# A change to a kernel

A Trainium2 kernel in raw Bass. Each change is traced through the code before it is run; then its result is given, and at the end why.

## The inputs

From the reference program:

~~~python
D_MODEL = 1024
BATCH = 1
SEQ = 512
DEPTH = 1
CHUNK = 64
Q_BLOCK = 128
ATT_HEADS = 8
ATT_HEAD_DIM = 64
ATT_WIDTH = ATT_HEADS * ATT_HEAD_DIM
IDX_HEADS = 8
IDX_DIM = 64
TOPK_MAX = 256
REL_BUCKETS = 32
REL_MAX_DIST = 1024
CONV_CH = 512
CONV_WIDTH = 31
N_BRANCH = 2
PEER_HEADS = 8
N_KEYS = 128
N_EXPERTS = N_KEYS * N_KEYS
PEER_QDIM = 256
PEER_HALF = PEER_QDIM // 2
PEER_TOPK = 16
PEER_TOKEN_BLOCK = 128
PLE_DIM = 256
EPS = 1e-6
IN_WIDTHS = (ATT_WIDTH, ATT_WIDTH, ATT_WIDTH, IDX_HEADS * IDX_DIM, IDX_DIM, IDX_HEADS, 2 * CONV_CH, N_BRANCH * D_MODEL)
IN_TOTAL = 3 * ATT_WIDTH + IDX_HEADS * IDX_DIM + IDX_DIM + IDX_HEADS + 2 * CONV_CH + N_BRANCH * D_MODEL
CONV_WIDTH_2 = D_MODEL // 2
CONV_GROUPS = 8
CONV_K = 3
ATTN_HEADS = 8
HEAD_DIM = 64
ATTN_WIDTH = ATTN_HEADS * HEAD_DIM
FFN_HIDDEN = 2816
FFN_CONV_K = 3
IN_SPLITS = (CONV_WIDTH_2, CONV_WIDTH_2, CONV_WIDTH_2, ATTN_WIDTH, ATTN_WIDTH, ATTN_WIDTH, ATTN_HEADS, N_BRANCH * D_MODEL)
def setup_inputs(seed=0):
    out = dict(first_inputs(seed))
    for name, value in second_inputs(seed + 1).items():
        if name != "x":
            out[name + "_2"] = value
    return out
def setup_inputs(seed=0):
    import zlib
    import numpy as np
    out = dict(_drawn_inputs(seed))
    spreads = {}
    factors = {'rel_bias': 3.009,
     'b_gate': 5.193,
     'q_norm_g': 3.77,
     'k_norm_g': 3.953,
     'conv_ln_b': 3.051,
     'ple_norm_g': 5.215,
     'norm_mix_g_2': 3.365,
     'b_gate_2': 8.0,
     'norm_ffn_g_2': 16.644,
     'norm_f_g_2': 7.76,
     'b_f_2': 3.771}
    for name, (base, spread) in spreads.items():
        noise = np.random.default_rng([zlib.crc32(name.encode()), seed]).standard_normal(out[name].shape)
        drawn = base * np.exp(spread * noise) if base else spread * noise
        out[name] = __import__('jax').numpy.asarray(drawn.astype(out[name].dtype))
    for name, factor in factors.items():
        out[name] = (out[name] * factor).astype(out[name].dtype)
    return out
~~~

## The kernel

This version passes the check below. Parts that the changes do not touch are left out, as marked.

~~~python
import numpy as np
import concourse.bass as bass
from concourse import mybir
from contextlib import ExitStack
P = 128
S, D = 512, 1024
TB = S // P
KT = D // P
H, HD = 8, 64
TOPK = 128
CT = 4
TAPS = 31
PH, PK = 8, 16
NSEL = PH * PK
NEXP = 128
GT = 32
GV = NEXP // 4
UCUT = [20, 20, 20, 20]
ULAST = 8
FT = 22
EPS = 1e-6
MASKED = -1.0e30
TAKEN = -3.0e38
REL = 640
STREAM = [("qi", 4), ("q", 4), ("k", 4), ("v", 4), ("glu", 8), ("gates", 16), ("mix", 8), ("w_out", 8),
# ... lines 26 to 28 left out
FIRST = {}
NPANEL = 0
for _name, _n in STREAM:
    FIRST[_name] = NPANEL
    NPANEL += _n
RING = 4
RAW = 2
VEC = [("attn_g", 8), ("b_gate", 16), ("q_g", 1), ("k_g", 1), ("conv_w", CT * TAPS), ("conv_b", CT), ("ln_g", CT),
       ("ln_b", CT), ("ffn_g", 8), ("ple_g", 8), ("mix_g2", 8), ("b_gate2", 16), ("conv_mix_w", CT * 3),
       ("ffn_g2", 8), ("conv_ffn_w", 2 * FT * 3), ("norm_f_g", 8), ("b_f", 8 * TB)]
VCOL = {}
NVEC = 0
# ... lines 41 to 43 left out
def build(nc, xT_d, pT_d, panels_d, vecs_d, wki_d, wwi_d, wf_d, wpp_d, subk_d, relb_d, onehot_d, out_d):
# ... lines 45 to 47 left out
    ALU = mybir.AluOpType
    ACT = mybir.ActivationFunctionType
    AX = mybir.AxisListType
    ds = bass.ds
    ctx = ExitStack()
    with ctx:
        def sem(name):
            return ctx.enter_context(nc.semaphore(name))
        def sb(name, shape, dt=f32, stack=ctx):
            return stack.enter_context(nc.sbuf_tensor(name, shape, dt))
        bank = [ctx.enter_context(nc.psum_tensor(f"bank{i}", [P, 512], f32)) for i in range(8)]
        rel_tab_d = nc.dram_tensor("rel_tab", (H, REL), f32)
        gelu_d = nc.dram_tensor("gelu_d", (GV, P, 4, S), f32).ap()
        gates_d = nc.dram_tensor("gates_d", (S // GT, P, P, GT), f32).ap()
        xT = sb("xT", [P, KT, S])
        ring = sb("ring", [P, RAW, D])
# ... lines 64 to 69 left out
        sq = sb("sq", [P, 2, S])
        rt = sb("rt", [P, 2, S])
        rs = sb("rs", [P, S])
        ops = ExitStack()
        wH = sb("wH", [P, RING, D], f32r, stack=ops)
        wL = sb("wL", [P, RING, D], f32r, stack=ops)
        hH = sb("hH", [P, KT, S], f32r, stack=ops)
        hL = sb("hL", [P, KT, S], f32r, stack=ops)
        att = ExitStack()
        gates = sb("gates", [P, 16, S], stack=att)
        vtok = sb("vtok", [P, TB, 512], stack=att)
        oT = sb("oT", [P, CT, S], stack=att)
        lg = sb("lg", [P, 2, S], stack=att)
        pad = sb("pad", [P, CT, TAPS - 1 + S], stack=att)
        padf = pad[:, :, :].rearrange("p a b -> p (a b)")
        ex = padf[:, 0:2 * S].rearrange("p (a b) -> p a b", a=2)
        pT = padf[:, 2 * S:4 * S].rearrange("p (a b) -> p a b", a=2)
        nmax = sb("nmax", [P, 4], stack=att)
        esum = sb("esum", [P, 4], stack=att)
        rsum = sb("rsum", [P, 4], stack=att)
        one = ExitStack()
        qkiT = sb("qkiT", [P, 12, S], stack=one)
        kiT = sq[:, 1, :]
        bias = sb("bias", [P, H, S], stack=one)
        MOFF = [0, 128, 384, 768]
# ... lines 95 to 174 left out
        panel_done = sem("panel_done")
        out_free = sem("out_free")
        hi_ready, lo_ready = sem("hi_ready"), sem("lo_ready")
# ... lines 178 to 191 left out
        rsum_ready, prob_ready = sem("rsum_ready"), sem("prob_ready")
        tr_ready, pT_ready, pv_ready, pv_used = sem("tr_ready"), sem("pT_ready"), sem("pv_ready"), sem("pv_used")
        u_sig, br_ready, mixed_ready = sem("u_sig"), sem("br_ready"), sem("mixed_ready")
        cv = sem("cv")
        cm_ready, cx_ready, csq_ready, cvar_ready, csd_ready, cn_ready = (sem(n) for n in (
            "cm_ready", "cx_ready", "csq_ready", "cvar_ready", "csd_ready", "cn_ready"))
        sc_mm, sc_ready, sc_used = sem("sc_mm"), sem("sc_ready"), sem("sc_used")
        g_shift, g_exp = sem("g_shift"), sem("g_exp")
        keys_ready, keys_tr = sem("keys_ready"), sem("keys_tr")
        hot_ready, spread_mm, spread_copied = sem("hot_ready"), sem("spread_mm"), sem("spread_copied")
        spread_out = [sem(f"spread_out{b}") for b in range(2)]
        gelu_out = [sem(f"gelu_out{s}") for s in range(4)]
        pair_in = [sem(f"pair_in{b}") for b in range(2)]
# ... lines 205 to 223 left out
            def __init__(self, eng, s):
                self.eng, self.sem, self.n = eng, s, 0
            def __call__(self, ins):
                ins.then_inc(self.sem, 1)
                self.n = self.n + 1
                self.eng.wait_ge(self.sem, self.n)
        def V(name, i=0, n=1):
            return vec[:, ds(VCOL[name] + i, n)] if not isinstance(i, int) else vec[:, VCOL[name] + i:VCOL[name] + i + n]
        NORMS = ["attn_g", "ffn_g", "ple_g", "mix_g2", "ffn_g2", "norm_f_g"]
        UNITS = [(qb, h) for qb in range(TB) for h in range(H)]
# ... lines 234 to 249 left out
        def _(pool):
# ... lines 251 to 258 left out
            step(g.memset(mean_h[0:64, 0:64], 1.0 / HD))
            step(g.memset(mean_h[64:128, 64:128], 1.0 / HD))
            g.memset(mask[:, 0:P], 0.0)
            step(g.affine_select(out=ident[:, :], in_=ident[:, :], compare_op=ALU.not_equal, fill=1.0, base=0,
                                 pattern=[[-1, P]], channel_multiplier=1))
            g.memset(mask[0:64, 64:P], MASKED).then_inc(const_ready, 1)
            def probs(first):
                for i in range(len(UNITS)):
                    qb, h = UNITS[i]
                    n = P * (qb + 1)
                    pool.wait_ge(rsum_ready, first + i + 1)
                    g.tensor_scalar(ex[:, i % 2, 0:n], ex[:, i % 2, 0:n], rsum[:, i % 4:i % 4 + 1], None, ALU.mult)\
                     .then_inc(prob_ready, 1)
            npan = [0]
            def rests(m):
                n0 = npan[0]
                def rest(s, count):
                    pool.wait_ge(hi_ready, count)
                    g.tensor_tensor(wL[:, s, :], ring[:, s % RAW, :], wH[:, s, :].bitcast(f32), ALU.subtract).then_inc(lo_ready, 1)
                assert n0 % RING == 0
                if m >= RING:
                    with pool.Fori(0, m // RING) as i:
                        for s in range(RING):
                            rest(s, i * RING + (n0 + s + 1))
                for n in range(n0 + m // RING * RING, n0 + m):
                    rest(n % RING, n + 1)
                npan[0] += m
            rests(FIRST["mix"] + RING)
            probs(0)
            rests(FIRST["peer_q"] - npan[0])
            pool.wait_ge(x_ready, 1)
            step(g.iota(iota16[:, :], pattern=[[1, PK]], base=0, channel_multiplier=0,
                        allow_small_or_imprecise_dtypes=True))
            g.iota(iota[:, :], pattern=[[1, P]], base=0, channel_multiplier=0,
                   allow_small_or_imprecise_dtypes=True).then_inc(peer_free, 1)
            rests(FIRST["cc"] + RING - npan[0])
            pool.wait_ge(x_ready, 3)
            g.memset(tri[:, :, :], 1.0)
            g.memset(causal[:, :], 0.0)
            g.memset(zpad[:, :, 0:2], 0.0)
            step(g.memset(negsel[:, :, :], 0.0))
            g.affine_select(out=tri[:, :, :], in_=tri[:, :, :], compare_op=ALU.is_ge, fill=0.0, base=0,
                            pattern=[[-P, TB], [1, S]], channel_multiplier=-1)
            g.affine_select(out=causal[:, :], in_=causal[:, :], compare_op=ALU.is_ge, fill=MASKED, base=0,
                            pattern=[[-1, P]], channel_multiplier=1)
            g.affine_select(out=negsel[:, :, :], in_=negsel[:, :, :], compare_op=ALU.not_equal, fill=-1.0, base=0,
                            pattern=[[-1, H], [0, P]], channel_multiplier=1).then_inc(two_const, 1)
            rests(FIRST["mix2"] + RING - npan[0])
            probs(len(UNITS))
            rests(FIRST["up"] + RING - npan[0])
            pool.wait_ge(x_ready, 4)
            g.memset(uppad[:, :, 0:2], 0.0).then_inc(pads_ready, 1)
            rests(NPANEL - npan[0])
        @block.scalar
        def _(act_e):
# ... lines 314 to 326 left out
            def square(src):
                if nsq[0] >= 2:
                    act_e.wait_ge(sq_used, nsq[0] - 1)
                a.activation(sq[:, nsq[0] % 2, :], src, ACT.Square).then_inc(sq_ready, 1)
                nsq[0] += 1
            def root(ps):
                act_e.wait_ge(sq_used, due[nms[0]])
                if nms[0] >= 2:
                    act_e.wait_ge(rt_used, nms[0] - 1)
                a.activation(rt[:, nms[0] % 2, :], ps, ACT.Sqrt, bias=epsc[:, :]).then_inc(rt_ready, 1)
                nms[0] += 1
            def norm(k):
                act_e.wait_ge(x_ready, k) if k else act_e.wait_ge(x_in, 32)
                for c in range(KT):
                    square(xT[:, c, :])
                root(bank[4][:, :])
            def upper(s, loads, done):
                act_e.wait_ge(panel_in[s % RAW], loads)
                if done is not None:
                    act_e.wait_ge(panel_done, done)
                a.activation(wH[:, s, :], ring[:, s % RAW, :], ACT.Copy).then_inc(hi_ready, 1)
            nup = [0]
            def uppers(m):
                for n in range(nup[0], nup[0] + m):
                    upper(n % RING, 16 * (n // RAW + 1), n + 1 - RING if n >= RING else None)
                nup[0] += m
            def evac_loop(n_panels, emit, ahead=True):
                n0 = npan[0]
                if n0 and emit is not None:
                    act_e.wait_ge(out_free, n0)
                assert not ahead or nup[0] == n0 + RING
                with act_e.Fori(0, n_panels // RING) as i:
                    for s in range(RING):
                        if emit is not None:
                            act_e.wait_ge(panel_done, i * RING + (n0 + s + 1))
                            emit(i, s).then_inc(out_free, 1)
                        if ahead:
                            upper(s, i * 32 + 16 * ((n0 + RING + s) // RAW + 1), i * RING + (n0 + s + 1))
                npan[0] += n_panels
                if ahead:
                    nup[0] += n_panels
# ... lines 368 to 383 left out
            diag = bass.AP(tensor=rel_ap.tensor, offset=1, ap=[[1, P], [REL, H], [1, S]])
            a.dma_start(bias[:, :, :], diag).then_inc(rel_in, 16)
            for j in range(3 * H):
                n = P * (j // H + 2)
# ... lines 388 to 391 left out
            evac_loop(8, lambda i, s: a.activation(qkiT[:, ds(i * RING + (s + 4), 1), :], bank[s][:, :], ACT.Copy))
            uppers(RING)
            act_e.wait_ge(panel_done, npan[0] + 4)
            for tb in range(TB):
                a.activation(vtok[:, tb, :], bank[tb][:, :], ACT.Copy).then_inc(out_free, 1)
            npan[0] += 4
            def gate_loop(bname):
                evac_loop(16, lambda i, s: a.activation(gates[:, ds(i * RING + s, 1), :], bank[s][:, :], ACT.Sigmoid,
                                                        bias=V(bname, i * RING + s)))
            act_e.wait_ge(relu_used, 3 * H)
            for c in range(CT):
                act_e.wait_ge(panel_done, npan[0] + 2)
                if c >= 2:
                    act_e.wait_ge(out_free, npan[0] - 2)
                a.activation(lg[:, c % 2, :], bank[(2 * c + 1) % 4][:, :], ACT.Sigmoid).then_inc(u_sig, 1)
                npan[0] += 2
                uppers(2)
            for c in range(8):
                square(qkiT[:, 4 + c, :])
                if c >= 1:
                    root(bank[4 + (c - 1) % 2][:, :])
            root(bank[5][:, :])
            gate_loop("b_gate")
            def attend(first):
                for i in range(len(UNITS) + 1):
                    if i < len(UNITS):
                        n = P * (UNITS[i][0] + 1)
                        act_e.wait_ge(lg_done, first + i + 1)
                        if i >= 2:
                            act_e.wait_ge(tr_ready, first + i - 1)
                        a.activation(ex[:, i % 2, 0:n], lg[:, i % 2, 0:n], ACT.Exp, bias=nmax[:, i % 4:i % 4 + 1],
                                     accum_out=esum[:, i % 4:i % 4 + 1]).then_inc(ex_ready, 1)
                    if i >= 1:
                        j = i - 1
                        n = P * (UNITS[j][0] + 1)
                        act_e.wait_ge(tr_ready, first + j + 1)
                        if j >= 2:
                            act_e.wait_ge(pv_ready, first + j - 1)
                        a.activation(pT[:, j % 2, 0:n], bank[6 + j % 2][:, 0:n], ACT.Copy).then_inc(pT_ready, 1)
            attend(0)
            act_e.wait_ge(sq_used, nsq[0])
            for c in range(CT):
                act_e.wait_ge(cx_ready, c + 1)
                if c >= 2:
                    act_e.wait_ge(cvar_ready, c - 1)
                a.activation(sq[:, c % 2, :], ybr[:, c, :], ACT.Square).then_inc(csq_ready, 1)
            act_e.wait_ge(cvar_ready, CT)
            act_e.wait_ge(rt_used, nms[0])
            a.activation(rt[:, 0, :], bank[5][:, :], ACT.Sqrt, bias=epsc[:, :]).then_inc(csd_ready, 1)
            for c in range(CT):
                act_e.wait_ge(cn_ready, c + 1)
# ... lines 443 to 449 left out
            def score_copies(tb):
                for q4 in range(4):
                    act_e.wait_ge(sc_mm, tb * 4 + q4 + 1)
                    if tb >= 1 and q4 == 0:
                        act_e.wait_ge(sc_used, tb)
                    a.activation(sc[:, q4 // 2, (q4 % 2) * 512:(q4 % 2) * 512 + 512], bank[4 + q4 % 2][:, :], ACT.Copy)\
                     .then_inc(sc_ready, 1)
# ... lines 457 to 459 left out
                def body(i, first):
                    for s in range(RING):
                        act_e.wait_ge(panel_done, i * RING + (n0 + s + 1))
                        if not first:
                            act_e.wait_ge(gelu_out[s], i * 16 + 16 * (u0 // RING))
                        a.activation(gelu[s], bank[s][:, :], ACT.Gelu_apprx_tanh).then_inc(out_free, 1)
                        upper(s, i * 32 + 16 * ((n0 + RING + s) // RAW + 1), i * RING + (n0 + s + 1))
                        act_e.wait_ge(out_free, i * RING + (n0 + s + 1))
                        a.dma_start(gelu_d[ds(i + u0 // RING, 1), :, s, :].rearrange("a p n -> (a p) n"), gelu[s])\
                         .then_inc(gelu_out[s], 16)
# ... lines 470 to 476 left out
            def gate_exp(tb):
                act_e.wait_ge(g_shift, tb + 1)
                a.activation(gate[:, :], gate[:, :], ACT.Exp).then_inc(g_exp, 1)
# ... lines 480 to 500 left out
            def pair_load(grp, b):
                a.dma_start(gin[:, b, :, :], gelu_d[ds(grp, 1), :, :, :].rearrange("a p s n -> (a p) s n"))\
                 .then_inc(pair_in[b], 16)
                a.dma_start(din[:, b, :, :, :].rearrange("p g s t -> p g (s t)"),
                            gates_d.rearrange("g p k t -> p g (k t)")[:, :, ds(grp * (4 * GT), 4 * GT)])\
                 .then_inc(pair_in[b], 16)
# ... lines 507 to 514 left out
            def second_pass(i, more):
                for b in range(2):
                    for s in range(RING):
                        upper(s, i * 64 + 16 * ((n0 + 4 * b + RING + s) // RAW + 1), i * 8 + (n0 + 4 * b + s + 1))
                    if more:
                        act_e.wait_ge(wgt_ready, i * 8 + 4 * (b + 1))
                        pair_load(i * 2 + (2 + b), b)
# ... lines 522 to 548 left out
            step(a.activation(z[:, 1, :], z[:, 1, :], ACT.Exp, scale=-1.0))
            a.activation(z[:, 1, :], z[:, 1, :], ACT.Ln, bias=1.0).then_inc(sp_ready, 1)
            evac_loop(4, lambda i, s: a.activation(qk2T[:, ds(i * RING + s, 1), :], bank[s][:, :], ACT.Copy,
                                                   scale=HD ** -0.5))
            evac_loop(4, lambda i, s: a.activation(qk2T[:, ds(i * RING + (s + 4), 1), :], bank[s][:, :], ACT.Copy))
            uppers(RING)
            act_e.wait_ge(panel_done, npan[0] + 4)
            for tb in range(TB):
                a.activation(vtok[:, tb, :], bank[tb][:, :], ACT.Copy).then_inc(out_free, 1)
            npan[0] += 4
            act_e.wait_ge(fT_mm, 1)
            a.activation(fT[:, :], bank[5][0:H, :], ACT.Copy).then_inc(fT_ready, 1)
            for h in range(H):
                act_e.wait_ge(nfk_mm, h + 1)
                a.activation(nfk[:, h, :], bank[6 + h % 2][:, :], ACT.Copy).then_inc(nfk_ready, 1)
            gate_loop("b_gate2")
            attend(len(UNITS))
            evac_loop(8 + 8, None)
            act_e.wait_ge(x_ready, 4)
            for c in range(KT):
                square(xT[:, c, :])
            root(bank[4][:, :])
            act_e.wait_ge(pads_ready, 1)
            n0 = npan[0]
            act_e.wait_ge(out_free, n0)
            def up_step(i, first):
                for s in range(RING):
                    act_e.wait_ge(panel_done, i * RING + (n0 + s + 1))
                    if not first:
                        act_e.wait_ge(up_conv, i * RING + (s + 1 - RING))
                    a.activation(uppad[:, s, 2:S + 2], bank[s][:, :], ACT.Copy).then_inc(out_free, 1)
                    upper(s, i * 32 + 16 * ((n0 + RING + s) // RAW + 1), i * RING + (n0 + s + 1))
                for s in (0, 2):
                    act_e.wait_ge(up_conv, i * RING + (s + 1))
                    a.activation(upc[s], upc[s], ACT.Silu).then_inc(up_silu, 1)
# ... lines 584 to 595 left out
        def _(pe):
# ... lines 597 to 599 left out
            def mm3(bk, w_hi, w_lo, x_hi, x_lo, start, stop, **kw):
                mm(bk, w_hi, x_hi, start=start, stop=False, **kw)
                mm(bk, w_hi, x_lo, start=False, stop=False, **kw)
                return mm(bk, w_lo, x_hi, start=False, stop=stop, **kw)
            def sum_square(bk, weights, first, last):
                pe.wait_ge(sq_ready, nsq[0] + 1)
                mm(bk, weights[:, :], sq[:, nsq[0] % 2, :], start=first, stop=last).then_inc(sq_used, 1)
                nsq[0] += 1
            def norm():
                for c in range(KT):
                    sum_square(bank[4][:, :], mean_d, c == 0, c == KT - 1)
            def gemm_loop(n_panels):
                n0 = npan[0]
                def body(i):
                    for s in range(RING):
                        if n0:
                            pe.wait_ge(out_free, i * RING + (n0 + s + 1 - RING))
                        pe.wait_ge(lo_ready, i * RING + (n0 + s + 1))
                        for kt in range(KT):
                            k = slice(kt * P, (kt + 1) * P)
                            last = mm3(bank[s][:, :], wH[:, s, k], wL[:, s, k], hH[:, kt, :], hL[:, kt, :],
                                       kt == 0, kt == KT - 1)
                        last.then_inc(panel_done, 1)
                if n_panels == RING:
                    body(0)
                else:
                    with pe.Fori(0, n_panels // RING) as i:
                        body(i)
                npan[0] += n_panels
# ... lines 629 to 641 left out
            def mix(a_hi, a_lo, b_hi, b_lo):
                n0 = npan[0]
                for n in range(8):
                    s = n % RING
                    pe.wait_ge(out_free, n0 if n < 2 else n0 + n - 1)
                    pe.wait_ge(lo_ready, n0 + n + 1)
                    for kt in range(KT):
                        hi, lo = (a_hi, a_lo) if kt < CT else (b_hi, b_lo)
                        k, c = slice(kt * P, (kt + 1) * P), kt % CT
                        last = mm3(bank[2 * (n % 2) + kt // CT][:, :], wH[:, s, k], wL[:, s, k],
                                   hi[:, c, :], lo[:, c, :], c == 0, c == CT - 1)
                    last.then_inc(panel_done, 1)
                npan[0] += 8
            def attend(qT, q0, k0, first):
                m = len(UNITS)
                for i in range(m + 2):
                    if i < m:
                        qb, h = UNITS[i]
                        n, r = P * (qb + 1), 64 * (h % 2)
                        if first + i >= 2:
                            pe.wait_ge(lg_done, first + i - 1)
                        mm(bank[4 + i % 2][:, 0:n], qT[r:r + 64, q0 + h // 2, qb * P:(qb + 1) * P],
                           qT[r:r + 64, k0 + h // 2, 0:n], start=True, stop=True).then_inc(lg_ready, 1)
                    if 1 <= i <= m:
                        j = i - 1
                        qb, h = UNITS[j]
                        pe.wait_ge(prob_ready, first + j + 1)
                        if first + j >= 2:
                            pe.wait_ge(pT_ready, first + j - 1)
                        for c in range(qb + 1):
                            last = nc.tensor.transpose(bank[6 + j % 2][:, c * P:(c + 1) * P],
                                                       ex[:, j % 2, c * P:(c + 1) * P], ident[:, :])
                        last.then_inc(tr_ready, 1)
                    if i >= 2:
                        j = i - 2
                        qb, h = UNITS[j]
                        pe.wait_ge(pT_ready, first + j + 1)
                        if first + j >= 2:
                            pe.wait_ge(pv_used, first + j - 1)
                        for c in range(qb + 1):
                            last = mm(bank[j % 2][:, 0:P], vtok[:, c, (h // 2) * P:(h // 2 + 1) * P],
                                      pT[:, j % 2, c * P:(c + 1) * P], start=(c == 0), stop=(c == qb))
                        last.then_inc(pv_ready, 1)
            pe.wait_ge(small_in, 80)
            for j in range(2):
                last = mm(bank[6 + j][0:H, 0:320], relb[:, :], onehot[:, j * 320:(j + 1) * 320], start=True, stop=True)
            last.then_inc(rel_ready, 1)
            pe.wait_ge(const_ready, 1)
            norm()
            pe.wait_ge(h_ready, 1)
# ... lines 692 to 715 left out
            gemm_loop(8)
            pe.wait_ge(relu_ready, 3 * H)
            for c in range(8):
                if c >= 2:
                    pe.wait_ge(rt_ready, c)
                sum_square(bank[4 + c % 2][:, :], mean_h, True, True)
            gemm_loop(16)
            pe.wait_ge(qk_ready, 8)
            pe.wait_ge(out_free, npan[0])
            attend(qkiT, 4, 8, 0)
            pe.wait_ge(cv, CT * TAPS)
            for c in range(CT):
                last = mm(bank[4][:, :], mean_c[:, :], ybr[:, c, :], start=(c == 0), stop=(c == CT - 1))
            last.then_inc(cm_ready, 1)
            for c in range(CT):
                pe.wait_ge(csq_ready, c + 1)
                mm(bank[5][:, :], mean_c[:, :], sq[:, c % 2, :], start=(c == 0), stop=(c == CT - 1)).then_inc(cvar_ready, 1)
            pe.wait_ge(br_split, 1)
            mix(oH, oL, yH, yL)
# ... lines 735 to 741 left out
            def key_scores(tb):
                for q4 in range(4):
                    if tb * 4 + q4 >= 2:
                        pe.wait_ge(sc_ready, tb * 4 + q4 - 1)
                    for c in range(4):
                        hc = q4 * 4 + c
                        last = mm(bank[4 + q4 % 2][:, c * P:(c + 1) * P], qpT[:, hc, tb * P:(tb + 1) * P],
                                  subk[:, hc, :], start=True, stop=True)
                    last.then_inc(sc_mm, 1)
# ... lines 751 to 756 left out
                def tokens(i, first):
                    for b in range(2):
                        for u in range(4 * b, 4 * b + 4):
                            pe.wait_ge(hot_ready, i * 8 + (t0 + u + 1))
                            if not first and u == 4 * b:
                                pe.wait_ge(spread_copied, i * 2 + (t0 // 4 + b - 1))
                            mm(bank[6 + b][:, (u % 4) * P:(u % 4 + 1) * P], hot2[:, u, :], hot1[:, u, :],
                               start=True, stop=True).then_inc(spread_mm, 1)
# ... lines 765 to 778 left out
            def experts(i, edge):
                for s in range(RING):
                    pe.wait_ge(lo_ready, i * RING + (n0 + s + 1))
                    pe.wait_ge(wgt_ready, i * RING + (s + 1))
                    for nt in range(KT):
                        k = slice(nt * P, (nt + 1) * P)
                        last = mm3(bank[nt][:, :], wH[:, s, k], wL[:, s, k], wgtH[:, s, :], wgtL[:, s, :],
                                   edge == "first" and s == 0, edge == "last" and s == RING - 1, skip_group_check=True)
                    last.then_inc(panel_done, 1)
# ... lines 788 to 831 left out
            last.then_inc(fT_mm, 1)
            pe.wait_ge(fT_ready, 2)
            for h in range(H):
                if h >= 2:
                    pe.wait_ge(nfk_ready, h - 1)
                mm(bank[6 + h % 2][:, :], negsel[:, h, :], fT[:, :], start=True, stop=True).then_inc(nfk_mm, 1)
            gemm_loop(16)
            pe.wait_ge(nfk_ready, H)
            pe.wait_ge(out_free, npan[0])
            attend(qk2T, 0, 4, len(UNITS))
            pe.wait_ge(br_split, 2)
            mix(yH, yL, oH, oL)
            pe.wait_ge(mixed_ready, 2)
# ... lines 845 to 850 left out
            pe.wait_ge(act_ready, FT)
            def down(s, count, hi, lo, first, last_tile):
                pe.wait_ge(lo_ready, count)
                for nt in range(KT):
                    k = slice(nt * P, (nt + 1) * P)
                    last = mm3(bank[nt][:, :], wH[:, s, k], wL[:, s, k], hi, lo, first, last_tile,
                               skip_group_check=True)
                last.then_inc(panel_done, 1)
# ... lines 859 to 868 left out
        def _(dve):
# ... lines 870 to 873 left out
            def split(hi, lo, x):
                step(v.tensor_copy(hi, x))
                return v.tensor_tensor(lo, x, hi.bitcast(f32), ALU.subtract)
            def norm_rs():
                dve.wait_ge(rt_ready, nrt[0] + 1)
                v.reciprocal(rs[:, :], rt[:, nrt[0] % 2, :]).then_inc(rt_used, 1)
                nrt[0] += 1
                dve.wait_ge(rt_used, nrt[0])
            def norm(k):
                norm_rs()
                for c in range(KT):
                    if k == 5:
                        last = v.scalar_tensor_tensor(xT[:, c, :], xT[:, c, :], V(NORMS[k], c), rs[:, :],
                                                      ALU.mult, ALU.mult)
                    else:
                        step(v.scalar_tensor_tensor(sq[:, c % 2, :], xT[:, c, :], V(NORMS[k], c), rs[:, :],
                                                    ALU.mult, ALU.mult))
                        last = split(hH[:, c, :], hL[:, c, :], sq[:, c % 2, :])
                return last
            def mix_evac():
                for n in range(8):
                    dve.wait_ge(panel_done, npan[0] + 1)
                    step(v.tensor_tensor(rs[:, :], bank[2 * (n % 2) + 1][:, :], gates[:, 8 + n, :], ALU.mult))
                    m = sq[:, n % 2, :]
                    v.tensor_tensor(m, bank[2 * (n % 2)][:, :], gates[:, n, :], ALU.mult).then_inc(out_free, 1)
                    npan[0] += 1
                    dve.wait_ge(out_free, npan[0])
                    step(v.tensor_tensor(m, m, rs[:, :], ALU.add))
                    step(split(hH[:, n, :], hL[:, n, :], m))
                dve.sem_inc(mixed_ready, 1)
            def add_to_x():
                n0 = npan[0]
                with dve.Fori(0, KT // RING) as i:
                    for s in range(RING):
                        dve.wait_ge(panel_done, i * RING + (n0 + s + 1))
                        x = xT[:, ds(i * RING + s, 1), :]
                        v.tensor_tensor(x, x, bank[s][:, :].rearrange("p (a n) -> p a n", a=1), ALU.add)\
                         .then_inc(out_free, 1)
                npan[0] += KT
                dve.wait_ge(out_free, npan[0])
                dve.sem_inc(x_ready, 1)
            def attend(first, logits):
                m = len(UNITS)
                for i in range(m + 2):
                    if i < m:
                        qb, h = UNITS[i]
                        n = P * (qb + 1)
                        dve.wait_ge(lg_ready, first + i + 1)
                        if i >= 2:
                            dve.wait_ge(ex_ready, first + i - 1)
                        logits(i, qb, h, n)
                    if 1 <= i <= m:
                        j = i - 1
                        dve.wait_ge(ex_ready, first + j + 1)
                        if first + j >= 4:
                            dve.wait_ge(prob_ready, first + j - 3)
                        v.reciprocal(rsum[:, j % 4:j % 4 + 1], esum[:, j % 4:j % 4 + 1]).then_inc(rsum_ready, 1)
                    if i >= 2:
                        j = i - 2
                        qb, h = UNITS[j]
                        r = 64 * (h % 2)
                        dve.wait_ge(pv_ready, first + j + 1)
                        v.tensor_copy(oT[r:r + 64, h // 2, qb * P:(qb + 1) * P], bank[j % 2][r:r + 64, 0:P])\
                         .then_inc(pv_used, 1)
# ... lines 938 to 975 left out
            for c in range(8):
                norm_rs()
                dve.wait_ge(out_free, 12)
                step(v.scalar_tensor_tensor(qkiT[:, 4 + c, :], qkiT[:, 4 + c, :], V("q_g" if c < 4 else "k_g"), rs[:, :],
                                            ALU.mult, ALU.mult))
                dve.sem_inc(qk_ready, 1)
            dve.wait_ge(out_free, FIRST["gates"])
            dve.wait_ge(const_ready, 1)
            for k in range(TAPS):
                for c in range(CT):
                    w = V("conv_w", c * TAPS + k)
                    src = upad[:, c, k:k + S]
                    if k == 0:
                        v.tensor_scalar(ybr[:, c, :], src, w, V("conv_b", c), ALU.mult, ALU.add).then_inc(cv, 1)
                    else:
                        dve.wait_ge(cv, (k - 1) * CT + c + 1)
                        v.scalar_tensor_tensor(ybr[:, c, :], src, w, ybr[:, c, :], ALU.mult, ALU.add).then_inc(cv, 1)
            dve.wait_ge(rel_in, 16)
            dve.wait_ge(const_ready, 1)
            def logits_one(i, qb, h, n):
                step(v.scalar_tensor_tensor(lg[:, i % 2, 0:n], bank[4 + i % 2][:, 0:n], HD ** -0.5,
                                            bias[:, h, 0:n][:, ::-1], ALU.mult, ALU.add))
                step(v.tensor_tensor(lg[:, i % 2, 0:n], lg[:, i % 2, 0:n], mask[:, MOFF[qb]:MOFF[qb] + n], ALU.add))
                v.tensor_reduce(nmax[:, i % 4:i % 4 + 1], lg[:, i % 2, 0:n], axis=AX.X, op=ALU.max, negate=True)\
                 .then_inc(lg_done, 1)
            attend(0, logits_one)
            dve.wait_ge(cm_ready, 1)
            for c in range(CT):
                v.tensor_tensor(ybr[:, c, :], ybr[:, c, :], bank[4][:, :], ALU.subtract).then_inc(cx_ready, 1)
            dve.wait_ge(csd_ready, 1)
            step(v.reciprocal(rs[:, :], rt[:, 0, :]))
            for c in range(CT):
                v.tensor_tensor(ybr[:, c, :], ybr[:, c, :], rs[:, :], ALU.mult).then_inc(cn_ready, 1)
            dve.wait_ge(br_ready, CT)
            dve.wait_ge(pv_used, len(UNITS))
            step(split(yH[:, :, :], yL[:, :, :], ybr))
            step(split(oH[:, :, :], oL[:, :, :], oT[:, :, :]))
            dve.sem_inc(br_split, 1)
            mix_evac()
            add_to_x()
            norm(1).then_inc(h_ready, 1)
            npan[0] += 16
            dve.wait_ge(peer_free, 1)
            def route(tb):
                for hc in range(16):
# ... lines 1021 to 1065 left out
                def tokens(i, first):
                    for b in range(2):
                        if not first:
                            dve.wait_ge(spread_mm, i * 8 + (t0 + 4 * b - 4))
                        v.tensor_tensor(hot2[:, 4 * b:4 * b + 4, :], iota[:, :].unsqueeze(1).to_broadcast([P, 4, P]),
                                        chosen[:, 2, ds(i * 8 + 4 * b, 4)].unsqueeze(2).to_broadcast([P, 4, P]),
                                        ALU.is_equal)
                        for u in range(4 * b, 4 * b + 4):
                            v.tensor_scalar(hot1[:, u, :], iota[:, :], chosen[:, 1, ds(i * 8 + u, 1)],
                                            chosen[:, 0, ds(i * 8 + u, 1)], ALU.is_equal, ALU.mult).then_inc(hot_ready, 1)
# ... lines 1076 to 1140 left out
            dve.wait_ge(sp_ready, 1)
            v.tensor_tensor(z[:, 2, :], z[:, 2, :], z[:, 1, :], ALU.subtract).then_inc(logf_ready, 1)
            dve.wait_ge(fT_mm, 2)
            v.tensor_copy(fq[:, :], bank[4][:, 0:TB * H]).then_inc(fT_ready, 1)
            dve.wait_ge(nfk_ready, H)
            dve.wait_ge(fT_ready, 2)
            npan[0] += 8 + 4 + 16
            def logits_two(i, qb, h, n):
                step(v.scalar_tensor_tensor(lg[:, i % 2, 0:n], bank[4 + i % 2][:, 0:n], fq[:, qb * H + h:qb * H + h + 1],
                                            nfk[:, h, 0:n], ALU.add, ALU.add))
                step(v.tensor_tensor(lg[:, i % 2, n - P:n], lg[:, i % 2, n - P:n], causal[:, :], ALU.add))
                v.tensor_reduce(nmax[:, i % 4:i % 4 + 1], lg[:, i % 2, 0:n], axis=AX.X, op=ALU.max, negate=True)\
                 .then_inc(lg_done, 1)
            attend(len(UNITS), logits_two)
            dve.wait_ge(pv_used, 2 * len(UNITS))
            dve.wait_ge(out_free, FIRST["q2"])
            step(split(yH[:, :, :], yL[:, :, :], ybr2[:, :, :]))
            step(split(oH[:, :, :], oL[:, :, :], oT[:, :, :]))
            dve.sem_inc(br_split, 1)
            mix_evac()
            add_to_x()
            norm(4).then_inc(h_ready, 1)
            n0 = npan[0]
            base = step.n
            with dve.Fori(0, 2 * FT // RING) as i:
                step.n = i * 10 + base
# ... lines 1167 to 1192 left out
def kernel(**inputs):
# ... lines 1194 to 1196 left out
    def tiles(w):
        kt, n = w.shape[0] // P, w.shape[1] // P
        return w.reshape(kt, P, n, P).transpose(2, 1, 0, 3).reshape(n, P, kt * P)
    def values(w):
        return w.reshape(4, 2, P, 512).transpose(0, 2, 1, 3).reshape(4, P, 2 * 512)
    def pairs(x, y):
        return np.stack([x, y], 1).reshape(-1, *x.shape[1:])
    w1, w2 = a["w_in"][0], a["w_in_2"][0]
    wq, wk, wv, wqi, wki, wwi, wglu, wgates = np.split(w1, np.cumsum([512, 512, 512, 512, 64, 8, 1024]), axis=1)
    cb, cc, cin, q2, k2, v2, wf, gates2 = np.split(w2, np.cumsum([512, 512, 512, 512, 512, 512, 8]), axis=1)
# ... lines 1207 to 1214 left out
    def col(v):
        v = v.reshape(-1, P, *v.shape[1:])
        return np.moveaxis(v, 1, 0).reshape(P, -1)
    ffn_w = col(a["conv_ffn_w_2"][0].T).reshape(P, 2, FT, 3).transpose(0, 2, 1, 3).reshape(P, -1)
    vecs = np.concatenate([
        col(a["attn_norm_g"][0]), col(a["b_gate"][0]), np.tile(a["q_norm_g"][0], 2)[:, None],
        np.tile(a["k_norm_g"][0], 2)[:, None], col(a["conv_w"][0, :, 0, :].T), col(a["conv_b"][0]),
        col(a["conv_ln_g"][0]), col(a["conv_ln_b"][0]), col(a["ffn_norm_g"][0]), col(a["ple_norm_g"][0]),
        col(a["norm_mix_g_2"][0]), col(a["b_gate_2"][0]), col(a["conv_mix_w_2"][0].T), col(a["norm_ffn_g_2"][0]),
        ffn_w, col(a["norm_f_g_2"]), np.tile(a["b_f_2"][0], (P, TB))], 1)
# ... lines 1225 to 1231 left out
        pT=np.ascontiguousarray(a["p"][0, 0].T.reshape(2, P, S).transpose(1, 0, 2)),
# ... lines 1233 to 1241 left out
    aps = [nc.dram_tensor("in_" + k, v.shape, mybir.dt.float32, kind="ExternalInput").ap() for k, v in args.items()]
    out = nc.dram_tensor("y", (P, KT, S), mybir.dt.float32, kind="ExternalOutput").ap()
# ... lines 1244 to 1248 left out
~~~

## The check

Each version is built for the chip and then run in the instruction-level simulator with its race detector on. The run must end, and the outputs must be finite and agree with the reference within bounds. A version can fail by a data race, a semaphore race, a deadlock, NaN or inf, wrong values, a read of memory that it has not written, or a refusal by the build. The simulator fills memory that was never written with NaN and refuses most reads of bytes that still belong to an earlier tile. The race detector takes semaphore waits and drains, with what follows from them, as order. Queue order serves between TensorE's matmuls and transposes, except in the row-tile case below; on another engine it does not order a compute instruction's write after an earlier compute instruction's read, whatever the distance. It also counts as data races, when nothing orders them, two engines on one PSUM bank and 32-partition quadrant, reads included; two matmuls from different row tiles of one tiling mode into one bank and quadrant; and two Pool instructions in which different Q7 cores both read or both write the same 16 partitions, the cores being counted from each operand's start partition. A wait on an engine's compute instruction covers its earlier compute instructions. Most reads of SBUF or PSUM bytes last written under another tensor's name are refused, padding included.

## Change 1, to the kernel above

~~~diff
--- before.py
+++ after.py
@@ -81,9 +81,8 @@
         oT = sb("oT", [P, CT, S], stack=att)
         lg = sb("lg", [P, 2, S], stack=att)
         pad = sb("pad", [P, CT, TAPS - 1 + S], stack=att)
-        padf = pad[:, :, :].rearrange("p a b -> p (a b)")
-        ex = padf[:, 0:2 * S].rearrange("p (a b) -> p a b", a=2)
-        pT = padf[:, 2 * S:4 * S].rearrange("p (a b) -> p a b", a=2)
+        ex = sq
+        pT = rt
         nmax = sb("nmax", [P, 4], stack=att)
         esum = sb("esum", [P, 4], stack=att)
         rsum = sb("rsum", [P, 4], stack=att)
@@ -195,6 +194,7 @@
         cv = sem("cv")
         cm_ready, cx_ready, csq_ready, cvar_ready, csd_ready, cn_ready = (sem(n) for n in (
             "cm_ready", "cx_ready", "csq_ready", "cvar_ready", "csd_ready", "cn_ready"))
+        gate_sig = sem("gate_sig")
         sc_mm, sc_ready, sc_used = sem("sc_mm"), sem("sc_ready"), sem("sc_used")
         g_shift, g_exp = sem("g_shift"), sem("g_exp")
         keys_ready, keys_tr = sem("keys_ready"), sem("keys_tr")
@@ -262,6 +262,9 @@
             step(g.affine_select(out=ident[:, :], in_=ident[:, :], compare_op=ALU.not_equal, fill=1.0, base=0,
                                  pattern=[[-1, P]], channel_multiplier=1))
             g.memset(mask[0:64, 64:P], MASKED).then_inc(const_ready, 1)
+            def rest(s, count):
+                pool.wait_ge(hi_ready, count)
+                g.tensor_tensor(wL[:, s, :], ring[:, s % RAW, :], wH[:, s, :].bitcast(f32), ALU.subtract).then_inc(lo_ready, 1)
             def probs(first):
                 for i in range(len(UNITS)):
                     qb, h = UNITS[i]
@@ -269,12 +272,12 @@
                     pool.wait_ge(rsum_ready, first + i + 1)
                     g.tensor_scalar(ex[:, i % 2, 0:n], ex[:, i % 2, 0:n], rsum[:, i % 4:i % 4 + 1], None, ALU.mult)\
                      .then_inc(prob_ready, 1)
+                    if i % 2:
+                        rest(npan[0] % RING, npan[0] + 1)
+                        npan[0] += 1
             npan = [0]
             def rests(m):
                 n0 = npan[0]
-                def rest(s, count):
-                    pool.wait_ge(hi_ready, count)
-                    g.tensor_tensor(wL[:, s, :], ring[:, s % RAW, :], wH[:, s, :].bitcast(f32), ALU.subtract).then_inc(lo_ready, 1)
                 assert n0 % RING == 0
                 if m >= RING:
                     with pool.Fori(0, m // RING) as i:
@@ -283,7 +286,7 @@
                 for n in range(n0 + m // RING * RING, n0 + m):
                     rest(n % RING, n + 1)
                 npan[0] += m
-            rests(FIRST["mix"] + RING)
+            rests(FIRST["gates"] + RING)
             probs(0)
             rests(FIRST["peer_q"] - npan[0])
             pool.wait_ge(x_ready, 1)
@@ -303,7 +306,7 @@
                             pattern=[[-1, P]], channel_multiplier=1)
             g.affine_select(out=negsel[:, :, :], in_=negsel[:, :, :], compare_op=ALU.not_equal, fill=-1.0, base=0,
                             pattern=[[-1, H], [0, P]], channel_multiplier=1).then_inc(two_const, 1)
-            rests(FIRST["mix2"] + RING - npan[0])
+            rests(FIRST["gates2"] + RING - npan[0])
             probs(len(UNITS))
             rests(FIRST["up"] + RING - npan[0])
             pool.wait_ge(x_ready, 4)
@@ -395,9 +398,10 @@
             for tb in range(TB):
                 a.activation(vtok[:, tb, :], bank[tb][:, :], ACT.Copy).then_inc(out_free, 1)
             npan[0] += 4
-            def gate_loop(bname):
-                evac_loop(16, lambda i, s: a.activation(gates[:, ds(i * RING + s, 1), :], bank[s][:, :], ACT.Sigmoid,
-                                                        bias=V(bname, i * RING + s)))
+            def sigmoids(bname):
+                for n in range(8):
+                    for c in (n, 8 + n):
+                        a.activation(gates[:, c, :], gates[:, c, :], ACT.Sigmoid, bias=V(bname, c)).then_inc(gate_sig, 1)
             act_e.wait_ge(relu_used, 3 * H)
             for c in range(CT):
                 act_e.wait_ge(panel_done, npan[0] + 2)
@@ -411,7 +415,6 @@
                 if c >= 1:
                     root(bank[4 + (c - 1) % 2][:, :])
             root(bank[5][:, :])
-            gate_loop("b_gate")
             def attend(first):
                 for i in range(len(UNITS) + 1):
                     if i < len(UNITS):
@@ -428,7 +431,13 @@
                         if j >= 2:
                             act_e.wait_ge(pv_ready, first + j - 1)
                         a.activation(pT[:, j % 2, 0:n], bank[6 + j % 2][:, 0:n], ACT.Copy).then_inc(pT_ready, 1)
+                    if i >= 2 and i % 2 == 0:
+                        act_e.wait_ge(panel_done, npan[0] + 1)
+                        a.activation(gates[:, i // 2 - 1, :], bank[2 + (i // 2 - 1) % 2][:, :], ACT.Copy).then_inc(out_free, 1)
+                        npan[0] += 1
+                        uppers(1)
             attend(0)
+            sigmoids("b_gate")
             act_e.wait_ge(sq_used, nsq[0])
             for c in range(CT):
                 act_e.wait_ge(cx_ready, c + 1)
@@ -561,8 +570,8 @@
             for h in range(H):
                 act_e.wait_ge(nfk_mm, h + 1)
                 a.activation(nfk[:, h, :], bank[6 + h % 2][:, :], ACT.Copy).then_inc(nfk_ready, 1)
-            gate_loop("b_gate2")
             attend(len(UNITS))
+            sigmoids("b_gate2")
             evac_loop(8 + 8, None)
             act_e.wait_ge(x_ready, 4)
             for c in range(KT):
@@ -654,6 +663,7 @@
                 npan[0] += 8
             def attend(qT, q0, k0, first):
                 m = len(UNITS)
+                n0 = npan[0]
                 for i in range(m + 2):
                     if i < m:
                         qb, h = UNITS[i]
@@ -662,6 +672,16 @@
                             pe.wait_ge(lg_done, first + i - 1)
                         mm(bank[4 + i % 2][:, 0:n], qT[r:r + 64, q0 + h // 2, qb * P:(qb + 1) * P],
                            qT[r:r + 64, k0 + h // 2, 0:n], start=True, stop=True).then_inc(lg_ready, 1)
+                        g, s = i // 2, (i // 2) % RING
+                        if i % 2 == 0:
+                            pe.wait_ge(out_free, n0 if g < 2 else n0 + g - 1)
+                            pe.wait_ge(lo_ready, n0 + g + 1)
+                        for kt in range(4 * (i % 2), 4 * (i % 2) + 4):
+                            k = slice(kt * P, (kt + 1) * P)
+                            last = mm3(bank[2 + g % 2][:, :], wH[:, s, k], wL[:, s, k], hH[:, kt, :], hL[:, kt, :],
+                                       kt == 0, kt == KT - 1)
+                        if i % 2:
+                            last.then_inc(panel_done, 1)
                     if 1 <= i <= m:
                         j = i - 1
                         qb, h = UNITS[j]
@@ -682,6 +702,7 @@
                             last = mm(bank[j % 2][:, 0:P], vtok[:, c, (h // 2) * P:(h // 2 + 1) * P],
                                       pT[:, j % 2, c * P:(c + 1) * P], start=(c == 0), stop=(c == qb))
                         last.then_inc(pv_ready, 1)
+                npan[0] += 16
             pe.wait_ge(small_in, 80)
             for j in range(2):
                 last = mm(bank[6 + j][0:H, 0:320], relb[:, :], onehot[:, j * 320:(j + 1) * 320], start=True, stop=True)
@@ -719,7 +740,6 @@
                 if c >= 2:
                     pe.wait_ge(rt_ready, c)
                 sum_square(bank[4 + c % 2][:, :], mean_h, True, True)
-            gemm_loop(16)
             pe.wait_ge(qk_ready, 8)
             pe.wait_ge(out_free, npan[0])
             attend(qkiT, 4, 8, 0)
@@ -835,7 +855,6 @@
                 if h >= 2:
                     pe.wait_ge(nfk_ready, h - 1)
                 mm(bank[6 + h % 2][:, :], negsel[:, h, :], fT[:, :], start=True, stop=True).then_inc(nfk_mm, 1)
-            gemm_loop(16)
             pe.wait_ge(nfk_ready, H)
             pe.wait_ge(out_free, npan[0])
             attend(qk2T, 0, 4, len(UNITS))
@@ -890,9 +909,10 @@
                                                     ALU.mult, ALU.mult))
                         last = split(hH[:, c, :], hL[:, c, :], sq[:, c % 2, :])
                 return last
-            def mix_evac():
+            def mix_evac(gates0):
                 for n in range(8):
                     dve.wait_ge(panel_done, npan[0] + 1)
+                    dve.wait_ge(gate_sig, gates0 + 2 * (n + 1))
                     step(v.tensor_tensor(rs[:, :], bank[2 * (n % 2) + 1][:, :], gates[:, 8 + n, :], ALU.mult))
                     m = sq[:, n % 2, :]
                     v.tensor_tensor(m, bank[2 * (n % 2)][:, :], gates[:, n, :], ALU.mult).then_inc(out_free, 1)
@@ -912,7 +932,7 @@
                 npan[0] += KT
                 dve.wait_ge(out_free, npan[0])
                 dve.sem_inc(x_ready, 1)
-            def attend(first, logits):
+            def attend(first, logits, meanwhile):
                 m = len(UNITS)
                 for i in range(m + 2):
                     if i < m:
@@ -928,6 +948,7 @@
                         if first + j >= 4:
                             dve.wait_ge(prob_ready, first + j - 3)
                         v.reciprocal(rsum[:, j % 4:j % 4 + 1], esum[:, j % 4:j % 4 + 1]).then_inc(rsum_ready, 1)
+                    meanwhile(i)
                     if i >= 2:
                         j = i - 2
                         qb, h = UNITS[j]
@@ -981,8 +1002,8 @@
                 dve.sem_inc(qk_ready, 1)
             dve.wait_ge(out_free, FIRST["gates"])
             dve.wait_ge(const_ready, 1)
-            for k in range(TAPS):
-                for c in range(CT):
+            def conv_tap(k):
+                for c in range(CT if k < TAPS else 0):
                     w = V("conv_w", c * TAPS + k)
                     src = upad[:, c, k:k + S]
                     if k == 0:
@@ -998,7 +1019,7 @@
                 step(v.tensor_tensor(lg[:, i % 2, 0:n], lg[:, i % 2, 0:n], mask[:, MOFF[qb]:MOFF[qb] + n], ALU.add))
                 v.tensor_reduce(nmax[:, i % 4:i % 4 + 1], lg[:, i % 2, 0:n], axis=AX.X, op=ALU.max, negate=True)\
                  .then_inc(lg_done, 1)
-            attend(0, logits_one)
+            attend(0, logits_one, conv_tap)
             dve.wait_ge(cm_ready, 1)
             for c in range(CT):
                 v.tensor_tensor(ybr[:, c, :], ybr[:, c, :], bank[4][:, :], ALU.subtract).then_inc(cx_ready, 1)
@@ -1011,7 +1032,7 @@
             step(split(yH[:, :, :], yL[:, :, :], ybr))
             step(split(oH[:, :, :], oL[:, :, :], oT[:, :, :]))
             dve.sem_inc(br_split, 1)
-            mix_evac()
+            mix_evac(0)
             add_to_x()
             norm(1).then_inc(h_ready, 1)
             npan[0] += 16
@@ -1151,13 +1172,13 @@
                 step(v.tensor_tensor(lg[:, i % 2, n - P:n], lg[:, i % 2, n - P:n], causal[:, :], ALU.add))
                 v.tensor_reduce(nmax[:, i % 4:i % 4 + 1], lg[:, i % 2, 0:n], axis=AX.X, op=ALU.max, negate=True)\
                  .then_inc(lg_done, 1)
-            attend(len(UNITS), logits_two)
+            attend(len(UNITS), logits_two, lambda i: None)
             dve.wait_ge(pv_used, 2 * len(UNITS))
             dve.wait_ge(out_free, FIRST["q2"])
             step(split(yH[:, :, :], yL[:, :, :], ybr2[:, :, :]))
             step(split(oH[:, :, :], oL[:, :, :], oT[:, :, :]))
             dve.sem_inc(br_split, 1)
-            mix_evac()
+            mix_evac(16)
             add_to_x()
             norm(4).then_inc(h_ready, 1)
             n0 = npan[0]
~~~

### Trace

1. The diff in order.
 - `ex = sq`, `pT = rt`: probabilities and their transposes leave `pad`.
 - New semaphore `gate_sig`.
 - Pool: `rest` is hoisted; `probs` does one `rest` per odd unit; the two preceding `rests` calls stop at `FIRST["gates"] + RING` and `FIRST["gates2"] + RING`.
 - ACT: `gate_loop` becomes Copy evacuations of banks 2/3 inside `attend`, with `uppers(1)`; `sigmoids` follows in place.
 - PE: both `gemm_loop(16)` go; `attend` does half a gate panel per unit into banks 2/3.
 - DVE: `mix_evac(gates0)` waits on `gate_sig`; `attend` calls `meanwhile(i)`, which is `conv_tap` in layer one.

2. Does `ex` in `sq` meet an earlier reader? Before `attend(0)` ACT squares eight head tiles, and `root` waits `sq_used`, so PE's reads are done. Exp also waits `lg_done`, which follows DVE's own use. In layer two DVE's `norm` wrote and split `sq`; `lg_done` is a later DVE instruction and covers it. Shape [P,2,S] holds `0:n`, n at most 512. Ordered.

3. Does `pT` in `rt` meet `norm_rs`? DVE waits `rt_used` inside `norm_rs` before `qk_ready`, and ACT writes `pT` after `tr_ready`, downstream of that. Afterwards, conv squares into `sq` wait `cx_ready`, which follows `cm_ready`, a PE instruction after every transpose and value matmul. `rt[:, 0, :]` is rewritten after `cvar_ready`, also PE. `mix_evac` writes `sq` after `pv_used` and `panel_done`. Each byte is written under the same names before it is read.

4. Panel arithmetic, layer one. `FIRST["gates"]` = 4+4+4+4+8 = 24 and `FIRST["mix"]` = 40. Pool finishes 28 rests; 32 units give 16 more, 44 in all, the old total, and 44 % 4 = 0 satisfies the assert. ACT has made 28 uppers by the glu end; 16 `uppers(1)` give 44, so `nup == npan + RING` holds at 40. PE adds 16 to `npan`.

5. Can the three queues block each other?
 - Pool at unit 1 wants `hi_ready` 29. ACT gives it at i=2, after `tr_ready` 2, which needs only `prob_ready` 2, issued before that rest, and after `panel_done` 25 from PE i=1.
 - PE i=4 (g=2) wants `out_free` 25: ACT i=2. It wants `lo_ready` 27, already met.
 - PE i=8 (g=4) wants `lo_ready` 29: Pool unit 1.
 - Generally PE i=2g wants the copy of panel g-2, made at ACT i=2g-2, which needs transposes only through PE i=2g-2.
 - Last: g=15 at i=30 wants `out_free` 38 and `lo_ready` 40. ACT i=32 copies it after `panel_done` 40.
 No cycle.

6. Banks. Logits use 4/5, transposes 6/7, values 0/1, gates 2/3. For g<2, `out_free` ≥ 24 proves the glu evacuations done. For g≥2 the wait `n0 + g - 1` is exactly the copy of g-2. The mix starts with `out_free` ≥ 40 and `br_split`, after `pv_used`. A gate group spans two units, but only its own bank 2 or 3 is involved, so another group's first matmul clears no bits of it: by the Trainium skill's PSUM page, clearing is per bank and quadrant. Logit bank parity equals head parity, so each logit bank sees one row tile.

7. Is `hH` still intact through attention? It is rewritten in `mix_evac`, after `panel_done` past 40. The slots `wH` and `wL` are rewritten after `panel_done` n-3 through `upper`.

8. `conv_tap`: i runs 0..33, taps 0..30, `range(0)` after. Each tap waits `cv` of the previous one, and PE's `cv` ≥ 124 stands after its `attend`. `upad` no longer shares storage with `ex`, so late taps read intact data. PE's bank-4 mean follows DVE's i=30 tap, later than the unit-30 logits read. Unit 31 read bank 5, and PE's write there waits on `csq_ready`, after `cx_ready`.

9. `sigmoids` reads what ACT itself copied. Does a wait stand between? `panel_done` 40 implies `out_free` 38, covering copies 0..13. For copy 14 (ACT i=30): `upper(42)` follows it, Pool's rest at unit 29 waits `hi_ready` 43, prob 31 follows, then transpose 31, and ACT waits `tr_ready` 32 at i=32. Covered.

10. Copy 15 (ACT i=32) has no such chain: `upper(43)` waits `panel_in` and an already met `panel_done` 40. The sigmoid of `gates[15]` is the sixteenth, so one `upper` and fifteen sigmoids, 512 or 1024 columns each, lie between. ACT is strict FIFO per the Trainium skill's TensorE page, eight deep. The measured stale case on its VectorE page is between consecutive instructions, and one intervening DVE operation removed it; the ScalarE case is not measured at distance. The stated distance-independent refusal is for a write after an earlier read, which this is not. It remains a possible race, not a certain one.

11. `gate_sig`: tile n needs gates n and 8+n, the first 2(n+1) increments; layer two adds 16. ACT alone increments it. ACT issues all sixteen before waiting for `cx_ready`, so nothing blocks. Layer-two copies over `gates` follow the layer-one `mix_evac` reads by a long chain. `out_free` comes from ACT alone for the gates, and DVE's next increment needs `panel_done` 41, after PE saw 40.

12. Layer two: `n0` is the v2 end; the `out_free` wait covers the `vtok` evacuations of banks 2/3, and `nfk_ready` H frees 6/7. The ordering is as in steps 5 and 6.

13. Weighing: counts, banks and the aliases close. The riskiest new access is the sigmoid read of `gates[:, 15, :]` after copy 15, separated by sixteen ACT instructions in a FIFO but by no wait; `gates[:, 14, :]` is closed by `act_e.wait_ge(tr_ready, first + j + 1)`. The forecast is a pass, with a data race as the alternative.

Verdict before the run: it passes the check (chance of passing: 66 in 100).

### Result

The version failed with a data race.

~~~text
RaceCondition: Single-core race (core 0)
READ(gates) without proper synchronization with prior op WRITE(gates) which is Activation instruction #204, but this READ is only synchronized with Activation instructions through #201.
Prior Instruction I-1036 : ACT Activation wait:S[panel_done]>=40 out=[dt.float32@gates_set+7680:[[8192, 128], [1, 512]]] in=[dt.float32@bank3_set:[[512, 128], [1, 512]], 0, 1, 0] func=ActivationFunctionType.Copy  update:S[out_free]++1
Current Instruction I-1055 : ACT Activation out=[dt.float32@gates_set+7680:[[8192, 128], [1, 512]]] in=[dt.float32@gates_set+7680:[[8192, 128], [1, 512]], dt.float32@vec_set+23:[[394, 128], [1, 1]], 1, 0] func=ActivationFunctionType.Sigmoid  update:S[gate_sig]++1
~~~

## Trying a fix

Step 10 found this. Write #204 is the copy into `gates[:, 15, :]` after `panel_done` 40; the read is the `sigmoids("b_gate")` activation of that tile, ordered only through #201. `sigmoids`, shared by both layers, must wait for the last `out_free` increment.

~~~diff
--- before.py
+++ after.py
@@ -400,4 +400,5 @@
             npan[0] += 4
             def sigmoids(bname):
+                act_e.wait_ge(out_free, npan[0])
                 for n in range(8):
                     for c in (n, 8 + n):
~~~

After `attend(0)`, ACT's `npan[0]` is 40, so the wait counts the copy of tile 15; layer two gets the same order from its own count. ACT itself has issued every counted increment, so it cannot deadlock. DVE's uncounted ones follow PE's mix, which waits for the same 40. The remaining risk is a second race in the moved convolution or the aliases, partly in code left out. Chance of passing: 84 in 100.

The patched version passed the check.

The pass confirms that the added wait cures the fault; it does not show behaviour on a chip, where the patched version was not run. The wait stands in the shared helper, so in each layer it orders all sixteen Sigmoids after the last Copy. "ACT itself has issued every counted increment" is false: DVE's `mix_evac` and `add_to_x` also raise `out_free`, and the layer-two wait counts those increments. PE waits for the earlier increments before `attend`, so no deadlock follows.

## Why change 1 failed

The check's statement decides: it takes semaphore waits and drains as order, and outside TensorE queue order does not stand in for them. A read on ACT of what ACT wrote therefore needs a wait or a drain that covers the write, directly or through a chain of waits. The old `gate_loop` applied Sigmoid straight from PSUM, so it did not reread `gates`.

Chip: the Trainium skill's VectorE page reports stale reads between consecutive DVE instructions, removed by one intervening DVE operation, and the same stale read for a ScalarE accumulator output used as the next scale. Harm at this distance is not settled.

The trace in hindsight. Step 10 found the exact pair and the absent wait, then discounted it. It leaned on "ACT is strict FIFO" and on the distance, and read the check's remark about writes after reads as though it left room for distance to order reads after writes. The printed `step` helper and ACT's own `act_e.wait_ge(out_free, ...)` before `a.dma_start(gelu_d...` show the kernel paying for such order. On ACT, queue order does not show that an earlier write is complete when a later instruction reads it; that should have made step 10 the finding, and step 13 should have forecast a failure by a data race.

Step 9's chain for copy 14 agrees with the result: its Sigmoid comes before that of tile 15 and raised no race. The counts in steps 4 to 6 hold on a recount.

To carry over. When a change makes an engine other than TensorE reread what it wrote itself, look for a wait or a drain, direct or through other engines, that covers each write before its read; under this check, intervening instructions in the same queue are no substitute.
